# A change to a kernel

A Trainium2 kernel in raw Bass. Each change is traced through the code before it is run; then its result is given, and at the end why.

## The inputs

From the reference program:

~~~python
D_MODEL = 1024
BATCH = 1
SEQ = 128
DEPTH = 2
DEC_BATCH = 1
DEC_SEQ = 512
PAST_LEN = 128
GRID_W = 64
HEAD_DIM = 64
A_HEADS = 8
A_KV_HEADS = 2
WINDOW = 128
ATTN_BLOCK = 128
B_HEADS = 4
CONV_W = 5
GDN_CHUNK = 64
C_HEADS = 4
HGRN_CHUNK = 64
D_A = A_HEADS * HEAD_DIM
D_KV = A_KV_HEADS * HEAD_DIM
D_B = B_HEADS * HEAD_DIM
D_C = C_HEADS * HEAD_DIM
D_MIX = D_A + D_B + D_C
D_IN = (D_A + 2 * D_KV) + (4 * D_B + 4 * B_HEADS) + 5 * D_C
D_FF = 2816
N_EXPERTS = 8
TOP_K = 2
EXPERT_FF = 1024
ROPE_THETA = 10000.0
NORM_EPS = 1e-5
MASK_VALUE = -1e30
TINY = 1e-30
F32 = jnp.float32
kernel_name = 'hybrid_flow_backbone_step'
~~~

The reference program's inputs, by name, type and shape:

~~~text
x_prompt: float32 [1, 128, 1024]
x_sample: float32 [1, 512, 1024]
cache_k: float32 [1, 2, 128, 2, 64]
cache_v: float32 [1, 2, 128, 2, 64]
state_gdn: float32 [1, 2, 2, 4, 64, 64]
state_hgrn: float32 [1, 2, 2, 4, 64, 64]
c: float32 [1, 1024]
c_ctx: float32 [1024]
w_mod: float32 [2, 1024, 6144]
b_mod: float32 [2, 6144]
w_in: float32 [2, 1024, 3088]
conv_w: float32 [2, 5, 768]
attn_sink: float32 [2, 8]
gdn_a_log: float32 [2, 2, 4]
gdn_dt_bias: float32 [2, 2, 4]
gdn_norm_w: float32 [2, 64]
hgrn_lb: float32 [2, 2, 256]
hgrn_norm_w: float32 [2, 64]
w_out: float32 [2, 1024, 1024]
ln_g: float32 [2, 2, 1024]
ln_b: float32 [2, 2, 1024]
ffn_w1: float32 [1, 1024, 2816]
ffn_w3: float32 [1, 1024, 2816]
ffn_w2: float32 [1, 2816, 1024]
moe_router: float32 [1, 1024, 8]
moe_router_b: float32 [1, 8]
moe_w1: float32 [1, 8, 1024, 1024]
moe_w3: float32 [1, 8, 1024, 1024]
moe_w2: float32 [1, 8, 1024, 1024]
~~~

## The kernel

This version passes the check below. Parts that the changes do not touch are left out, as marked.

~~~python
from contextlib import ExitStack
import numpy as np
import concourse.bass as bass
from concourse import mybir
ALU = mybir.AluOpType
ACT = mybir.ActivationFunctionType
F32 = mybir.dt.float32
F16 = mybir.dt.float16
BF16 = mybir.dt.bfloat16
AX_X = mybir.AxisListType.X
P = 128
D = 1024
KT = D // P
LAT = 512
CTX = 128
NT = LAT + CTX
TT = NT // P
DEPTH = 2
HD = 64
D_IN = 3088
D_FF = 2816
NE = 8
# ... lines 23 to 26 left out
SLAB = 256
# ... lines 28 to 32 left out
SLOTS = 4
# ... lines 34 to 37 left out
ATT_SCALE = HD ** -0.5
# ... lines 39 to 41 left out
_WIDTH = [("ident", P), ("sel", 2), ("blk", P), ("rot", P), ("rev", 2 * P), ("am", 5 * P), ("tie", 64), ("mean", 1), ("tile", 17),
          ("gap", 4), ("hg", 2 * 8 * P), ("room", 2 * 8 * P), ("cos", LAT), ("sin", LAT),
          ("zero", D), ("near", 2 * 6 * 32)]
CONST_AT = {}
# ... lines 46 to 89 left out
    before = np.where(b >= a, 0.0, -1e30)
    after = np.where(b <= a, 0.0, -1e30)
# ... lines 92 to 111 left out
def psum_plan():
# ... lines 113 to 115 left out
    for l in range(DEPTH):
# ... lines 117 to 143 left out
        for u in range(UNITS):
            n, x = divmod(u, 4)
            j += [f"{2 + u % 2}:A{u}"]
            j += [f"0:E{u + 2}"] if u + 2 < UNITS else []
            j += [f"1:hk{n + 1}"] if x == 0 and n < 4 else []
# ... lines 149 to 157 stand in the diff
        while sum(":" not in (x or "") for x in names) % SLOTS:
# ... lines 159 to 165 stand in the diff
            if n == at:
                base[l] = list(turns)
        slot = turn % SLOTS
# ... lines 169 to 177 left out
def weight_plan():
# ... lines 179 to 194 left out
    plan, turns, base, split, split_base, order = {}, [0] * 3, {}, {}, {}, []
# ... lines 196 to 208 left out
    return plan, base, [n for n in names if n], split, split_base
# ... lines 210 to 214 left out
def backbone_kernel(nc, x_prompt, x_sample, cache_k, cache_v, state_gdn, state_hgrn, c, c_ctx, w_mod, b_mod, w_in,
# ... lines 216 to 218 left out
    PS, PS_BASE = psum_plan()
    WP, WP_BASE, WNAMES, SPLIT, SPLIT_BASE = weight_plan()
    SLABS = [D_FF // SLAB]
# ... lines 222 to 227 left out
    with ctx:
# ... lines 229 to 236 left out
        ADDR = {}
        def sem(name):
            return ctx.enter_context(nc.semaphore(name))
        const = sb("const", [P, NRES])
        xT = sb("xT", [P, KT, NT])
        hTf = sb("hT", [P, KT * NT])
        arena = sb("arena", [P, KT * NT + 5 * NT])
        extra = sb("extra", [P, 2560])
# ... lines 245 to 255 left out
        modT = sb("modT", [P, DEPTH, 48, 2])
# ... lines 257 to 260 left out
        lbt = sb("lbt", [P, 512])
# ... lines 262 to 265 left out
        modrow = sb("modrow", [P, 1024])
# ... lines 267 to 269 left out
        ps = ctx.enter_context(nc.psum_tensor("ps", [P, SLOTS, 1024], F32))
# ... lines 271 to 287 left out
        id16 = over("id16", [P, P], ADDR["revb"], F16)
# ... lines 289 to 297 left out
        def mem(t, at, *shape):
            v = t[:, at:at + int(np.prod(shape))]
            if len(shape) == 2:
                return v.rearrange("p (a b) -> p a b", a=shape[0])
            if len(shape) == 3:
                return v.rearrange("p (a b c) -> p a b c", a=shape[0], b=shape[1])
            return v
# ... lines 305 to 314 left out
        lnm = [mem(const, CONST_AT["hg"][0] + 32 * i, 2, KT, 2) for i in range(3)]
        lnr = mem(const, CONST_AT["hg"][0] + 96, 3, 2, KT)
        ident, blk, rot, am, tie = (cst(n) for n in ("ident", "blk", "rot", "am", "tie"))
        hT = mem(hTf, 0, KT, NT)
        h2 = parts(hTf[:, :], KT, NT)
        wr2 = parts(wr16[:, :], KT, NE)
        mean = cst("mean").broadcast_to([P, P])
# ... lines 322 to 336 left out
        lg, top, comb, first, picked, pos, runs = (mem(rts, 40 * i, TT, NE) for i in range(7))
# ... lines 338 to 354 left out
        yacc = mem(arena, 0, KT, NT)
# ... lines 356 to 362 left out
        vaf = va[:, :, :].rearrange("p t n -> p (t n)")
        osq, osqL, osqC = mem(spare, 0, 2, NT), mem(mix, 2048, 2, NT)[:, :, 0:LAT], mem(mix, 3328, 2, P)
        ors, orsL, orsC = mem(spare, 1280, NT), [mem(spare, 1280, LAT), vaf[:, 0:LAT]], mem(spare, 1792, 2, P)
        oat = [mem(spare, 1024 + P * i, P) for i in range(4)]
        oa2 = parts(hTf[:, 0:4 * NT], 4, NT)
        og2, oh2 = ([v.bitcast(F16).rearrange("p (t n) -> p t n", t=2)[:, :, i * NT:(i + 1) * NT] for i in range(2)]
# ... lines 369 to 374 stand in the diff
        TT2 = [mem(arena, 7168 + 512 * i, 2, 8, 32) for i in range(2)]
        W5 = mem(arena, 8192, 4, 32)
        CS = [mem(extra, 1024 * i, 4, 256) for i in range(2)]
        CS0, LTc = mem(extra, 2048, 256), mem(extra, 2304, 2, 4, 32)
# ... lines 379 to 406 left out
        rows = mem(extra, 1024, 3, P)
# ... lines 408 to 410 left out
        ps_full = [sem(f"ps_full{i}") for i in range(SLOTS)]
        ps_free = [sem(f"ps_free{i}") for i in range(SLOTS)]
# ... lines 413 to 424 stand in the diff
        st_full = [sem(f"st_full{i}") for i in range(3 * MQ)]
        xg_in = [sem(f"xg_in{i}") for i in range(2)]
# ... lines 427 to 433 stand in the diff
        xg16 = [xg[:, j, :].bitcast(F16) for j in range(2)]
        w13p = [[h.rearrange("p (k n) -> p k n", k=KT) for h in halves(w13[i][:, :], 4096, 4096)] for i in range(3)]
        w2p = [[h.rearrange("p (t n) -> p t n", t=2) for h in halves(w2m[i][:, :], 2048, 2048)] for i in range(2)]
        bank = [ps[:, b // 2, (b % 2) * 512:(b % 2) * 512 + 512] for b in range(8)]
# ... lines 438 to 442 left out
        class Lane:
            def __init__(self, eng, chain):
                self.eng, self.chain, self.made, self.took = eng, chain, {}, {}
            def do(self, ins, to=None):
                s = to or self.chain
                self.made[s] = self.made.get(s, 0) + 1
                ins.then_inc(sg[s], 1)
                self.eng.wait_ge(sg[s], self.made[s])
            def need(self, s, n=1):
                self.took[s] = self.took.get(s, 0) + n
                self.eng.wait_ge(sg[s], self.took[s])
            def full(self, job):
                slot, turn = PS[job]
                self.eng.wait_ge(ps_full[slot], turn + 1)
                return ps[:, slot]
            def free(self, ins, job):
                slot, turn = PS[job]
                ins.then_inc(ps_free[slot], 1)
                self.eng.wait_ge(ps_free[slot], turn + 1)
            def done(self, job):
                slot, turn = PS[job]
                self.eng.wait_ge(ps_free[slot], turn + 1)
# ... lines 465 to 476 left out
        def split_parts(what):
            region, n, _ = split_of(what)
# ... lines 479 to 492 left out
        def last_row(d):
            return P - 1 if d == 0 else 0
# ... lines 495 to 501 stand in the diff
            if n == 4:
                return None, 0, P, LAT, None, ()
# ... lines 504 to 508 left out
        def _(sp):
# ... lines 510 to 512 left out
            def first_mods(slot):
                w = w_mod[0].rearrange("(k p) n -> p k n", p=P)
                dst = ([(mem(mix, 0, KT, 1024), 0, 1024)], [(mem(hTf, 0, KT, 512), 1024, 1536)],
                       [(MOD0[6], 1536, 1792), (MOD0[7], 1792, 2048)])[slot]
                for o, a, b in dst:
                    sp.dma_start(o, w[:, :, a:b]).then_inc(w_full[slot], 64 // len(dst))
            constants(0, HEAD, "c_in")
            first_mods(0)
            for t in range(TT):
                src, r = xo[t]
# ... lines 523 to 529 stand in the diff
                    return
                l, what = last[slot]
                if what == "ffn":
                    sp.wait_ge(sg["w_lo"], SPLIT_BASE[l] + 3 * (SLABS[l] - 1) + slot + 1)
                elif what.startswith("mod"):
                    bank, turn = PS[f"{l}.mp{what[3:]}"]
                    sp.wait_ge(ps_full[bank], turn + 1)
                else:
                    sp.wait_ge(sg["w_lo"], SPLIT[f"{l}.{what}"] + 1)
            def fetch(name):
                slot, turn = WP[name]
# ... lines 541 to 570 left out
            def slab(l, w1, w3, w2, i):
                for slot, src, dst in ((0, w1, wpiece(0)), (1, w3, wpiece(1)),
                                       (2, w2, wbuf[:, 2, :].rearrange("p (t n) -> p t n", t=2))):
                    sp.wait_ge(sg["w_lo"], i * 3 + (SPLIT_BASE[l] + slot - 2))
                    sp.dma_start(dst, src).then_inc(w_full[slot], 64)
            for l in range(DEPTH):
                lo = 0 if l == 0 else WNAMES.index("1.qa0")
                for name in WNAMES[lo:WNAMES.index(f"{l}.wo3") + 1]:
                    if name == "0.wo0":
                        blank = table[:, CONST_AT["zero"][0]:CONST_AT["zero"][0] + D]
                        for j in range(MT):
                            sp.dma_start(xs_rows[j * P:(j + 1) * P, :], blank).then_inc(sg["zero_in"], 16)
                    if name == f"{l}.wo0":
# ... lines 584 to 589 stand in the diff
                        constants(HG0, HG1, "hg_in")
                    if name == f"{l}.kv":
# ... lines 592 to 612 left out
            slot, turn = PS["1.wo7"]
            sp.wait_ge(ps_full[slot], turn + 1)
            for s in range(MQ):
                if s == MQ - 1:
                    sp.wait_ge(sg["h_ready"], H_ALL)
                for p in range(3):
                    stage(slice(0, 1), s, p)
            for t in range(TT):
                slot, turn = PS[f"1.xk{t}"]
                sp.wait_ge(ps_free[slot], turn + 1)
# ... lines 623 to 651 left out
        def _(pool):
            L = Lane(pool, "pool_chain")
            g = nc.gpsimd
            def lower(l, what):
                L.need("w_hi")
                _, n, _ = split_of(what)
                L.do(g.tensor_tensor(split_parts(what)[1], wpiece(WP[f"{l}.{what}"][0], n), split_parts(what)[0],
                                     ALU.subtract), "w_lo")
            def send(l, S, dst):
                for f in range(2):
                    pool.dma_start(heads_of(dst[0, l], f), head(S, f)).then_inc(sg["out_done"], 16)
# ... lines 663 to 669 stand in the diff
                pool.dma_start(cachek[:, :], cache_k[0, l].rearrange("t g d -> t (g d)")).then_inc(sg["cache_in"], 16)
                pool.dma_start(cachev[:, :], cache_v[0, l].rearrange("t g d -> t (g d)")).then_inc(sg["cache_in"], 16)
                L.do(g.memset(mem(mix, 0, PADN), 0.0), "pad_zero")
                for what in IN_PIECES[2:]:
                    lower(l, what)
# ... lines 675 to 688 left out
                    L.do(g.tensor_tensor(oa2[1][:, t, c], oat[x % 4], oa2[0][:, t, c], ALU.subtract), "oa_lo")
# ... lines 690 to 728 left out
                        L.do(g.tensor_copy(LT[n % 3][r, :, r], TT2[n % 2][r, 1]), "tt_ready" if b == 3 else None)
# ... lines 730 to 778 left out
                L.do(g.tensor_tensor(osqL, hT[:, 6:8, 0:LAT], hT[:, 6:8, 0:LAT], ALU.mult), "o_sq")
                for what in OUT_PIECES:
                    lower(l, what)
# ... lines 782 to 787 stand in the diff
                def slab(i):
                    for j in range(3):
                        pool.wait_ge(sg["w_hi"], i * 3 + (sbase + j + 1))
                        v = parts(SPLIT_FFN[j], KT, 256)
                        g.tensor_tensor(v[1], wpiece(j), v[0], ALU.subtract).then_inc(sg["w_lo"], 1)
                    for t in range(2):
                        pool.wait_ge(sg["a_hi"], i * 2 + (A_BASE[l] + t + 1))
                        g.tensor_tensor(a2[1][:, t], gbuf[:, t], a2[0][:, t], ALU.subtract).then_inc(sg["a_lo"], 1)
# ... lines 796 to 812 left out
            for s in range(MS + 3):
# ... lines 814 to 818 left out
                if s < MS:
                    pool.wait_ge(sg["m_ahi"], s + 1)
                    g.tensor_tensor(a16[:, s % 2, 1, :], aval[:, s % 2, :], a16[:, s % 2, 0, :],
                                    ALU.subtract).then_inc(sg["m_alo"], 1)
# ... lines 823 to 834 left out
        def _(act):
# ... lines 836 to 840 left out
            def upper(l, what):
                slot, turn = WP[f"{l}.{what}"]
                _, n, before = split_of(what)
                act.wait_ge(w_full[slot], 64 * (turn + 1))
                L.do(a.activation(wpiece(slot, n), wpiece(slot, n), ACT.Copy, scale=WS))
                if before:
                    L.full(release(l, before))
                L.do(a.activation(split_parts(what)[0], wpiece(slot, n), ACT.Copy), "w_hi")
            def upper_h(l, shift, scale):
                for k in range(KT):
                    if k >= 3 and k % 2:
                        act.wait_ge(sg["h_ready"], k - 1)
                    for g_, a0, a1 in groups:
                        o = zmod[0][:, a0:a1] if k % 2 else h2[0][:, k, a0:a1]
                        L.do(a.activation(o, xT[:, k, a0:a1], ACT.Identity, scale=modT[:, l, scale + k, g_:g_ + 1],
# ... lines 856 to 861 stand in the diff
            act.dma_start(crows[0:8, :], c[0].rearrange("(k p) -> k p", p=P)).then_inc(sg["c_in"], 16)
            act.dma_start(crows[8:16, :], c_ctx.rearrange("(k p) -> k p", p=P)).then_inc(sg["c_in"], 16)
            par_in = [(rows[0:96, 0, :], b_mod.rearrange("l (t p) -> (l t) p", p=P)),
                      (rows[0:32, 1, :], ln_g.rearrange("l i (k p) -> (l i k) p", p=P)),
                      (rows[32:64, 1, :], ln_b.rearrange("l i (k p) -> (l i k) p", p=P)),
# ... lines 867 to 880 left out
            for i in range(4):
                mod_row(0, i)
            for t in range(TT):
                s = L.full(f"xt{t}")
                copy(xT[:, :, t * P:(t + 1) * P], s.rearrange("p (k i) -> p k i", k=KT), f"xt{t}")
            s = L.full("par")
# ... lines 887 to 899 stand in the diff
                    act.wait_ge(sg["out_done"], OUTS * l)
                for t in range(4):
                    if t == 2:
                        upper(l, "kv")
                    copy(qk[:, t, :], L.full(J(f"q{t}"))[:, 0:NT], J(f"q{t}"), IWS)
                upper(l, "b0")
# ... lines 906 to 938 left out
                def exps(x):
# ... lines 940 to 945 left out
                    for f in range(2):
                        ins = a.activation(S[:, f, 0:w], s[:, f, 0:w], ACT.Exp, bias=sm[:, 2 + f:3 + f],
                                           scale=ATT_SCALE if l else 1.0, accum_out=sm[:, 4 + f:5 + f])
                        L.free(ins, j) if l and f else L.do(ins)
                    L.do(a.activation(sm[:, 6:8], sm[:, 6:8], ACT.Exp), "sm_exp")
                def output(x):
                    n, t = units[x]
                    j = J(f"O{n}_{t}")
                    if x >= 4:
                        act.wait_ge(sg["oa_lo"], UNITS * l + x - 3)
# ... lines 956 to 1000 left out
                if l == 0:
                    act.wait_ge(sg["oa_lo"], UNITS)
# ... lines 1003 to 1007 left out
                act.dma_start(near.rearrange("p d v i -> p (d v i)"),
                              table[:, CONST_AT["near"][0]:NCONST]).then_inc(sg["near_in"], 16)
# ... lines 1010 to 1085 left out
                for i in range(7):
                    a_, b_, s_, p_ = i < 5, 0 < i < 6, i > 1, i < 4
# ... lines 1088 to 1118 left out
                def wide(u):
                    n, x = divmod(u, 4)
                    L.done(J(f"A{u}"))
                    s = ps[:, 2 + u % 2].rearrange("p (f i) -> p f i", f=2)[:, :, 192:320]
                    if u == 0:
                        L.need("ah_clear")
                    if n >= 2:
                        L.full(J(f"hs{n - 2}"))
                    for i, (kr, w, qr) in enumerate(wide_blocks(x // 2)):
                        L.do(a.activation(AH[n % 2][kr:kr + w, x:x + 5:4, qr:qr + w], s[kr:kr + w, :, qr:qr + w], ACT.Copy),
                             "wide_ready" if i == 2 else None)
# ... lines 1130 to 1177 left out
                L.do(a.activation(oh2[0][:, :, LAT:NT], hT[:, 6:8, LAT:NT], ACT.Copy), "om_hi")
                for what in OUT_PIECES[2:]:
                    upper(l, what)
                def norm(i):
# ... lines 1182 to 1211 stand in the diff
                    for j, (bank, k) in enumerate(((1, -2), (3, -2), (3, 0))):
                        act.wait_ge(w_full[j], i * 64 + 64 * (WP_BASE[l][j] + 1))
                        a.activation(wpiece(j), wpiece(j), ACT.Copy, scale=WS).then_inc(sg["w_scaled"], 1)
                        act.wait_ge(sg["w_scaled"], i * 3 + (3 * A_BASE[l] // 2 + j + 1))
                        act.wait_ge(ps_full[bank], i * 3 + (base[bank] + k))
                        a.activation(parts(SPLIT_FFN[j], KT, 256)[0], wpiece(j), ACT.Copy).then_inc(sg["w_hi"], 1)
                def hidden(i):
                    for t in range(2):
                        act.wait_ge(ps_full[t], i * 3 + (base[t] + 1))
                        a.activation(gbuf[:, t], ps[:, t, 0:NT], ACT.Silu, scale=IWS).then_inc(ps_free[t], 1)
                    for t in range(2):
                        act.wait_ge(ps_free[2 + t], i * 3 + (base[2 + t] + 1))
                        a.activation(a2[0][:, t], gbuf[:, t], ACT.Copy).then_inc(sg["a_hi"], 1)
                    act.wait_ge(sg["a_lo"], i * 2 + (A_BASE[l] + 2))
                weights(0)
                norm(1)
                hidden(0)
                with act.Fori(1, SLABS[0]) as s:
                    weights(s)
                    hidden(s)
                L.made["w_hi"] = sbase + 3 * SLABS[l]
                act.preload_act_table_set("natural_log_exp_and_others")
                for i, what in enumerate(("qa0", "qa1")):
                    b = 2 * i + 1
                    act.wait_ge(ps_full[b], 3 * (SLABS[l] - 1) + base[b] + 1)
                    upper(l + 1, what)
                norm(2)
            def rows_h(t):
                copy(htok[:, t, :].bitcast(F16), L.full(f"1.ht{t}").bitcast(F16), f"1.ht{t}")
            def rows_x(t):
# ... lines 1242 to 1257 stand in the diff
                    act.wait_ge(st_full[3 * (s % MQ) + p], 16 * (s // MQ + 1))
                    if s >= 3:
# ... lines 1260 to 1262 left out
                    a.activation(quarter(s, p)[0], staged(s, p), ACT.Copy, scale=WS).then_inc(sg["m_hi13"], 1)
            def upper2(s):
# ... lines 1265 to 1269 left out
                a.activation(w2p[s % 2][0], staged(s, 2), ACT.Copy, scale=WS).then_inc(sg["m_hi2"], 1)
            def gathered(j):
# ... lines 1272 to 1274 left out
                a.activation(xgT[:, j % 2, 0:KT, :], bank[4].bitcast(F16).rearrange("p (k n) -> p k n", k=KT),
                             ACT.Copy).then_inc(sg["m_xhi"], 1)
# ... lines 1277 to 1280 left out
            for s in range(MS + 3):
                if s >= 6 and s % MQ == 2:
# ... lines 1283 to 1286 left out
                    a.activation(yb[j % 2][:, 0:512], bank[6], ACT.Copy, scale=IWS).then_inc(sg["m_yact"], 1)
# ... lines 1288 to 1291 left out
                if s < MS:
# ... lines 1293 to 1295 left out
                    a.activation(sgate[:, s % 2, :], bank[s % 2][:, 0:256], ACT.Silu, scale=IWS).then_inc(sg["m_silu"], 1)
                if 0 <= s - 1 < MS:
                    upper2(s - 1)
                if s < MS:
# ... lines 1300 to 1302 left out
                    a.activation(a16[:, s % 2, 0, :], aval[:, s % 2, :], ACT.Copy).then_inc(sg["m_ahi"], 1)
            act.preload_act_table_set("natural_log_exp_and_others")
            act.wait_ge(sg["gates_ready"], 1)
            def weigh(t):
                act.wait_ge(yg_in[t], 32)
                a.activation(yg[:, 0, t, :], yg[:, 0, t, :], ACT.Identity, scale=tq[:, 1, t:t + 1]).then_inc(sg["mix_ready"], 1)
            def standard(t):
# ... lines 1310 to 1312 left out
                a.activation(st[:, 14:15], st[:, 14:15], ACT.Exp, scale=-0.5).then_inc(sg["lnr_ready"], 1)
# ... lines 1314 to 1373 left out
        def _(dve):
            L = Lane(dve, "dve_chain")
            v_ = nc.vector
            def tt(o, x, y, op, to=None, job=None):
                ins = v_.tensor_tensor(o, x, y, op)
                L.free(ins, job) if job else L.do(ins, to)
            def ts(o, x, s1, op0, s2=None, op1=ALU.bypass, to=None, job=None):
                ins = v_.tensor_scalar(o, x, s1, s2, op0, op1)
                L.free(ins, job) if job else L.do(ins, to)
            def stt(o, x, s, y, op0, op1, to=None, job=None):
                ins = v_.scalar_tensor_tensor(out=o, in0=x, scalar=s, in1=y, op0=op0, op1=op1)
                L.free(ins, job) if job else L.do(ins, to)
# ... lines 1386 to 1415 left out
            def norm(l, i):
                n, _ = norm_of(l, i)
                z, r = nbuf[l % 2], mrstd[:, :] if l % 2 else rstd
                j = f"{l}.mean{i}"
                s = L.full(j)
                def wide(v, c):
                    return v[:, c].unsqueeze(1).broadcast_to([P, KT, c.stop - c.start])
# ... lines 1423 to 1441 stand in the diff
                    ts(xT[:, k, :], xT[:, k, :], lnr[:, n, 0, k:k + 1], ALU.mult, lnr[:, n, 1, k:k + 1], ALU.add)
            def mod_chunk(l, c):
                j = f"{l}.mt{c}"
                M = modT[:, l, 8 * c:8 * c + 8, :]
                s = L.full(j)[:, 0:16].rearrange("p (t g) -> p t g", g=2)
                b = par[:, 48 * l + 8 * c:48 * l + 8 * c + 8].unsqueeze(2).broadcast_to([P, 8, 2])
# ... lines 1448 to 1455 left out
            for l in range(DEPTH):
# ... lines 1457 to 1511 left out
                def scores(x):
                    n, t = units[x]
                    _, _, w, _, m0, _ = window(n)
# ... lines 1515 to 1587 left out
                wide = lambda j: L.full(J(j)).rearrange("p (m i) -> p m i", m=8)
# ... lines 1589 to 1622 left out
                def first_tiles(n):
# ... lines 1624 to 1626 left out
                    if n >= 2:
                        dve.wait_ge(sg["tt_ready"], 5 * l + n - 1)
                        dve.wait_ge(sg["t64_ready"], 5 * l + n - 1)
# ... lines 1630 to 1670 left out
                dve.wait_ge(sg["near_in"], 16 * (l + 1))
# ... lines 1672 to 1676 left out
                for i in range(7):
                    a_, b_, s_, p_ = i < 5, 0 < i < 6, i > 1, i < 4
# ... lines 1679 to 1719 left out
                def lower(lo, o, hi):
                    L.need("om_hi")
                    tt(lo, o, hi, ALU.subtract, to="om_lo")
# ... lines 1723 to 1746 left out
                lat, last = slice(0, LAT), slice(LAT, NT)
                for t in range(2):
                    gated(hT[:, 6 + t, lat], orsL[t], gbc[:, 2 + t, lat], 2)
                for t in range(2):
                    lower(oh2[1][:, t, lat], hT[:, 6 + t, lat], oh2[0][:, t, lat])
                L.need("ah_ready", 2)
                update(SH, L.full(J("hs4")), ebl[1], J("hs4"), 4, 6)
                gated(hT[:, 6:8, last], orsC, gbc[:, 2:4, last], 2)
                lower(oh2[1][:, :, last], hT[:, 6:8, last], oh2[0][:, :, last])
# ... lines 1756 to 1761 stand in the diff
                        stt(xT[:, m, a0:a1], s[:, a0:a1], modT[:, l, 16 + m, g:g + 1], xT[:, m, a0:a1], ALU.mult, ALU.add,
                            job=J(f"wo{m}") if g else None)
# ... lines 1764 to 1767 left out
                base = PS_BASE[l]
                def slab(i):
                    for t in range(2):
                        dve.wait_ge(ps_full[2 + t], i * 3 + (base[2 + t] + 1))
                        dve.wait_ge(ps_free[t], i * 3 + (base[t] + 1))
                        v_.scalar_tensor_tensor(out=gbuf[:, t], in0=ps[:, 2 + t, 0:NT], scalar=IWS, in1=gbuf[:, t],
                                                op0=ALU.mult, op1=ALU.mult).then_inc(ps_free[2 + t], 1)
                def summed(i, m):
                    b = m % 4
                    dve.wait_ge(ps_full[b], i * 3 + (base[b] + 2 + m // 4))
                    v_.tensor_tensor(yacc[:, m], yacc[:, m], ps[:, b, 0:NT], ALU.add).then_inc(ps_free[b], 1)
                with dve.Fori(0, SLABS[0] - 1) as s:
                    slab(s)
# ... lines 1781 to 1794 stand in the diff
            def lower13(s):
                for p in range(2):
                    dve.wait_ge(sg["m_hi13"], 2 * s + p + 1)
                    q = quarter(s, p)
                    v_.scalar_tensor_tensor(out=q[1], in0=staged(s, p), scalar=WS, in1=q[0], op0=ALU.mult,
                                            op1=ALU.subtract).then_inc(sg["m_lo13"], 1)
            def lower2(s):
                dve.wait_ge(sg["m_hi2"], s + 1)
                q = w2p[s % 2]
                v_.scalar_tensor_tensor(out=q[1], in0=staged(s, 2), scalar=WS, in1=q[0], op0=ALU.mult,
                                        op1=ALU.subtract).then_inc(sg["m_lo2"], 1)
            def gathered(j):
# ... lines 1807 to 1809 left out
                v_.tensor_copy(xgT[:, j % 2, KT:2 * KT, :],
                               bank[5].bitcast(F16).rearrange("p (k n) -> p k n", k=KT)).then_inc(sg["m_xlo"], 1)
# ... lines 1812 to 1815 left out
            for s in range(MS + 3):
# ... lines 1817 to 1823 left out
                if 0 <= s - 2 < MS:
# ... lines 1825 to 1827 left out
                    v_.tensor_copy(aT[:, (s - 2) % 3, :], bank[2 + s % 2].bitcast(F16)[:, 0:512]).then_inc(sg["m_at"], 1)
# ... lines 1829 to 1857 left out
            def spread(t):
                dve.wait_ge(sg["xn_ready"], t + 1)
# ... lines 1860 to 1868 left out
        def _(pe):
            L = Lane(pe, None)
            mm_, tr_ = nc.tensor.matmul, nc.tensor.transpose
            def open_(job):
                slot, turn = PS[job]
                if turn:
                    pe.wait_ge(ps_free[slot], turn)
                return ps[:, slot]
            def close(ins, job):
                ins.then_inc(ps_full[PS[job][0]], 1)
            def piece(name):
                slot, turn = WP[name]
                pe.wait_ge(w_full[slot], 64 * (turn + 1))
                return wpiece(slot)
            def mm(o, w, x, first=True, last=True):
                return mm_(o, w, x, start=first, stop=last, skip_group_check=True)
            def wide(s, w, x, first, last):
                mm(s[:, 0:LAT], w, x[:, 0:LAT], first, last)
                return mm(s[:, LAT:NT], w, x[:, LAT:NT], first, last)
# ... lines 1888 to 1906 left out
            def by_pieces(s, w):
                for _, c in PIECES:
                    L.need("h_ready")
                    ins = []
                    for t in range(2):
                        for k in range(KT):
                            for i, o in ((0, 0), (0, 1), (1, 0)):
                                last = mm(s[t][:, c], w[i][:, k, t * P:(t + 1) * P], h2[o][:, k, c], k + i + o == 0,
# ... lines 1915 to 1961 left out
            for l in range(DEPTH):
# ... lines 1963 to 2007 left out
                def score(x):
                    n, t = units[x]
                    cache_at, band_at, w, tok, _, edge = window(n)
# ... lines 2011 to 2022 left out
                def output(x):
                    n, t = units[x]
                    cache_at, band_at, w, tok, _, _ = window(n)
# ... lines 2026 to 2205 left out
                def new_values(n):
                    j, Tt = J(f"vn{n}"), LT[n % 3]
                    L.done(J(f"t{n}_6"))
                    pe.wait_ge(sg["t6_act"], 5 * l + n + 1)
# ... lines 2210 to 2265 left out
                for i in range(7):
                    a_, b_, s_, p_ = i < 5, 0 < i < 6, i > 1, i < 4
# ... lines 2268 to 2313 left out
                def carry(n):
                    L.need("ah_ready")
                    pe.wait_ge(sg["wide_ready"], UNITS * l + 4 * n + 4)
# ... lines 2317 to 2337 left out
                for u in range(UNITS):
# ... lines 2339 to 2347 left out
                    if u >= 2:
                        pe.wait_ge(sg["wide_ready"], UNITS * l + u - 1)
# ... lines 2350 to 2378 left out
                lat, last = [slice(0, LAT)], [slice(LAT, NT)]
# ... lines 2380 to 2387 left out
                pe.wait_ge(sg["oa_lo"], UNITS * (l + 1))
                pe.wait_ge(sg["om_lo"], 5 * l + 2)
# ... lines 2390 to 2392 left out
                pe.wait_ge(sg["om_lo"], 5 * l + 4)
# ... lines 2394 to 2400 left out
                mixer(2, range(KT), lat)
                pe.wait_ge(sg["om_lo"], 5 * l + 5)
# ... lines 2403 to 2416 stand in the diff
                        close(ins, j)
                for m in range(3, KT):
                    open_(J(f"wo{m}"))
                    close(mixer(m, range(KT), lat + last), J(f"wo{m}"))
# ... lines 2421 to 2424 left out
                    if m > 4:
                        average(1, m - 2)
                average(1, 6)
                close(average(1, 7), J("mean1"))
                variance(1)
# ... lines 2430 to 2436 stand in the diff
                        pe.wait_ge(ps_free[j], i * 3 + base[j])
                        w = parts(SPLIT_FFN[j // 2], KT, 256)
                        if first and j < 2:
                            if j == 0:
                                pe.wait_ge(ps_free[1], base[1])
                                for t, ins in enumerate(by_pieces([ps[:, t] for t in range(2)], w)):
                                    ins.then_inc(ps_full[t], 1)
                            continue
                        for k in range(KT):
                            ins = three(ps[:, j], [v[:, k, (j % 2) * P:(j % 2 + 1) * P] for v in w], [v[:, k] for v in h2],
                                        k == 0, k == KT - 1)
                        ins.then_inc(ps_full[j], 1)
                    pe.wait_ge(sg["w_lo"], i * 3 + (sbase + 3))
                    w2 = parts(SPLIT_FFN[2], 2, 1024)
                    def down(m, t):
                        return three(ps[:, m % 4], [v[:, t, m * P:(m + 1) * P] for v in w2], [v[:, t] for v in a2],
                                     t == 0, t == 1)
                    pe.wait_ge(sg["a_lo"], i * 2 + (A_BASE[l] + 1))
                    for m in range(3):
                        pe.wait_ge(ps_free[m], i * 3 + (base[m] + 1))
                        down(m, 0)
                    pe.wait_ge(sg["a_lo"], i * 2 + (A_BASE[l] + 2))
                    for m in range(KT):
                        b = m % 4
                        if m >= 3:
# ... lines 2462 to 2508 stand in the diff
            def gathered(j):
                pe.wait_ge(xg_in[j % 2], 16 * (j // 2 + 1))
# ... lines 2511 to 2583 left out
~~~

## The check

Each version is built for the chip and then run in the instruction-level simulator with its race detector on. The run must end, and the outputs must be finite and agree with the reference within bounds. A version can fail by a data race, a semaphore race, a deadlock, NaN or inf, wrong values, a read of memory that it has not written, or a refusal by the build. The simulator fills memory that was never written with NaN and refuses most reads of bytes that still belong to an earlier tile. The race detector takes semaphore waits and drains, with what follows from them, as order. Queue order serves between TensorE's matmuls and transposes, except in the row-tile case below; on another engine it does not order a compute instruction's write after an earlier compute instruction's read, whatever the distance. It also counts as data races, when nothing orders them, two engines on one PSUM bank and 32-partition quadrant, reads included; two matmuls from different row tiles of one tiling mode into one bank and quadrant; and two Pool instructions in which different Q7 cores both read or both write the same 16 partitions, the cores being counted from each operand's start partition. A wait on an engine's compute instruction covers its earlier compute instructions. Most reads of SBUF or PSUM bytes last written under another tensor's name are refused, padding included.

## Change 1, to the kernel above

~~~diff
--- before.py
+++ after.py
@@ -149,9 +149,9 @@
             j += [f"1:rs{x - 1}"] if u in (1, 2) else []
             j += [f"1:hs{n - 1}"] if x == 1 and n else []
         j += ["1:rsL", "0:wo0", "1:hs4", "2:wo1", "1:rsC", "3:wo2", "1:wo3", "0:wo4", "2:wo5", "1:wo6", "0:wo7"]
-        j += ["3:mean1", "2:var1a", "1:var1b", "0:var1c"]
+        j += ["3:mean1", "2:var1a", "1:var1b", "0:var1c", "3:var1d"]
         if l % 2:
-            j += ["router", "ht0", "ht1", "ht2", "xk0", "xk1", "rank", "ht3", "ht4", "xk2", "xk3", "xk4"]
+            j += ["2:router", "1:ht0", "0:ht1", "3:ht2", "1:ht3", "0:ht4", "3:xk0", "2:rank", "1:xk1", "0:xk2", "3:xk3", "2:xk4"]
         names += [mod_job(x) if x[0] == "*" else f"{l}.{x}" for x in j]
         if l % 2:
             continue
@@ -159,7 +159,7 @@
             names.append(None)
         loops[l] = len(names)
         names += [f"{l}.ffn"] * (12 * (D_FF // SLAB))
-        names += [f"{l}.0:mean2", f"{l}.1:var2a", f"{l}.2:var2b", f"{l}.3:var2c"]
+        names += [f"{l}.0:mean2", f"{l}.1:var2a", f"{l}.2:var2b", f"{l}.3:var2c", f"{l}.0:var2d"]
     plan, turns, base, turn = {}, [0] * SLOTS, {}, 0
     for n, name in enumerate(names):
         for l, at in loops.items():
@@ -369,6 +369,8 @@
                     for v in (spare[:, 0:2 * NT], mix[:, 2048:2048 + 2 * NT]))
         def mixed(i, k):
             return oa2[i][:, k] if k < 4 else (og2, oh2)[k // 2 - 2][i][:, k % 2]
+        diag = [mem(lbt, P * i, P) for i in range(4)] + [vaf[:, P * i:P * i + P] for i in range(4)]
+        brow = extra[0:1, 0:D]
         LT = [mem(arena, 1024 * i, 8, P) for i in range(3)]
         AT = [mem(arena, 3072 + 1024 * i, 8, P) for i in range(3)]
         DM = mem(arena, 6144, 8, P)
@@ -413,12 +415,12 @@
         sg = {n: sem(n) for n in (
             "act_chain dve_chain pool_chain "
             "c_in tab_in hg_in x_in rope_in cache_in state_in out_done yt_out w_hi w_lo wr_hi wr_ready "
-            "w_scaled mod_ready x_ready hi_ready oa_lo om_hi om_lo a_hi a_lo "
+            "w_scaled mod_ready row_b hi_ready oa_lo om_hi om_lo a_hi a_lo "
             "pad_cols lb_in lb_exp h_ready pad_zero conv_done conv_silu rope_ready sm_in sm_exp prob_ready "
             "f_in f_ln lf_ready l2_sq l2_r l2_ready ab_in ab_exp la_ready "
             "eg_ready dm_in dm_exp kg_ready vb_ready kd_ready qg_ready cs_ready t_ready t_turned lt_ready "
             "hg_ready lp_hi lp_lo kk_exp kk_ready kw_ready qb_ready qe_ready ke_ready ac_ready ah_ready o_zero o_sq oc_ready oc_sq rs_ready o_ready "
-            "near_in wide_ready ltc_ready t64_clear t64_ready tt_ready t5_act t6_act ah_clear z_ready centred sq_ready rstd_ready scaled xn_ready v_in v_exp "
+            "near_in wide_ready ltc_ready t64_clear t64_ready tt_ready t5_act t6_act ah_clear centred sq_ready rstd_ready scaled xn_ready v_in v_exp "
             "g2_out zero_in id_ready x1_first x1_out picked_ready slots_ready tiles_ready gates_ready xs_out "
             "m_hi13 m_lo13 m_hi2 m_lo2 m_xt m_xhi m_xlo m_up m_silu m_act m_ahi m_alo m_turn m_at "
             "m_down m_yact m_ydve row_in xr_in mix_ready lnv_ready lnr_ready lnx_ready lnb_ready").split()}
@@ -427,7 +429,7 @@
         yg_in = [sem(f"yg_in{i}") for i in range(TT)]
         ys_out = [sem(f"ys_out{i}") for i in range(2)]
         OUTS = 16 * 6
-        H_ALL = KT + 3 * 3
+        H_ALL = KT + 3 * 4
         def halves(v, at, n):
             h = v.bitcast(F16)
             return [h[:, at * i:at * i + n] for i in range(2)]
@@ -495,7 +497,7 @@
         xo = [(x_sample, t * P) for t in range(4)] + [(x_prompt, 0)]
         yo = [(y_sample, t * P) for t in range(4)] + [(y_prompt, 0)]
         groups = ((0, 0, LAT), (1, LAT, NT))
-        PIECES = ((0, slice(0, 256)), (0, slice(256, LAT)), (1, slice(LAT, NT)))
+        PIECES = ((0, slice(0, 128)), (0, slice(128, 320)), (0, slice(320, LAT)), (1, slice(LAT, NT)))
         def norm_of(l, i):
             return (i - 1 if l == 0 else 2), (24, 32, l) if i == 1 else (0, 8, l + 1)
         def window(n):
@@ -523,7 +525,6 @@
                 sp.dma_start(xin[:, t, :], src[0, r:r + P, :]).then_inc(sg["x_in"], 16)
             constants(HEAD, HG0, "tab_in")
             first_mods(1)
-            first_mods(2)
             last = [None] * 3
             def freed(slot):
                 if last[slot] is None:
@@ -584,6 +585,8 @@
                         slot, turn = PS[f"{l}.gs4"]
                         sp.wait_ge(ps_full[slot], turn + 1)
                     fetch(name)
+                    if name == "0.qa0":
+                        first_mods(2)
                     if name == "0.b2":
                         slot, turn = PS["0.mp7"]
                         sp.wait_ge(ps_full[slot], turn + 1)
@@ -663,7 +666,7 @@
             for l in range(DEPTH):
                 lower(l, "qa0")
                 lower(l, "qa1")
-                L.need("h_ready", 6 if l else KT)
+                L.need("h_ready", 8 if l else KT)
                 if l:
                     pool.wait_ge(sg["out_done"], OUTS * l)
                 pool.dma_start(mem(arena, 4096, 2 * LAT), table[:, NRES:NRES + 2 * LAT]).then_inc(sg["rope_in"], 16)
@@ -782,6 +785,8 @@
                     if what == "wo1":
                         L.done(f"{l}.hs4")
                         send(l, SH, new_sh)
+                        if l:
+                            pool.dma_start(brow, ln_b[1, 0:1]).then_inc(sg["row_b"], 16)
                 if l % 2:
                     continue
                 base, sbase = PS_BASE[l], SPLIT_BASE[l]
@@ -856,6 +861,8 @@
                                           bias=modT[:, l, shift + k, g_:g_ + 1]), "hi_ready" if g_ and k % 2 == 0 else None)
                     if k % 2:
                         L.do(a.activation(h2[0][:, k, :], zmod[0], ACT.Copy), "hi_ready")
+                    if k == 5:
+                        upper(l, "qa1")
             def mod_row(l, i):
                 j = f"{l}.mp{i}"
                 copy(modrow[:, (i % 4) * 256:(i % 4 + 1) * 256], L.full(j)[:, 0:256], j)
@@ -887,13 +894,14 @@
             copy(par[:, 0:96], s[:, 0:96])
             copy(par[:, P:P + 124], s[:, P:P + 124])
             copy(par[:, 2 * P:2 * P + 4], s[:, 2 * P:2 * P + 4], "par")
-            for i in range(4, 8):
-                mod_row(0, i)
+            mod_row(0, 4)
+            mod_row(0, 5)
+            upper(0, "qa0")
+            mod_row(0, 6)
+            mod_row(0, 7)
             for l in range(DEPTH):
                 J = lambda name: f"{l}.{name}"
                 if l == 0:
-                    upper(l, "qa0")
-                    upper(l, "qa1")
                     L.need("mod_ready")
                     upper_h(l, 0, 8)
                 else:
@@ -1182,30 +1190,34 @@
                     z, r = nbuf[l % 2], mrstd[:, :] if l % 2 else rstd
                     at, _ = norm_of(l, i)
                     def root(v):
-                        j, c = J(f"var{i}{'abc'[v]}"), PIECES[v][1]
+                        j, c = J(f"var{i}{'abcd'[v]}"), PIECES[v][1]
                         L.free(a.activation(r[:, c], L.full(j)[:, 0:c.stop - c.start], ACT.Ln, bias=eps[:, 0:1]), j)
                         L.do(a.activation(r[:, c], r[:, c], ACT.Exp, scale=-0.5), "rstd_ready")
-                    def modulated(v):
+                    def upper_of(v):
                         g_, c = PIECES[v]
                         L.need("scaled")
-                        for k in range(KT):
+                        for k in range(KT) if v == 2 else ():
                             L.do(a.activation(z[:, k, c], xT[:, k, c], ACT.Identity, scale=lnm[at][:, 0, k, g_:g_ + 1],
                                               bias=lnm[at][:, 1, k, g_:g_ + 1]))
                         L.do(a.activation(h2[0][:, :, c], z[:, :, c], ACT.Copy), "hi_ready")
-                    for v, (_, c) in enumerate(PIECES):
-                        L.done(J(f"mean{i}")) if v == 2 else L.need("centred")
+                    def square(v):
+                        c = PIECES[v][1]
+                        L.done(J(f"mean{i}")) if v == 3 else L.need("centred")
                         L.do(a.activation(z[:, :, c], xT[:, :, c], ACT.Square), "sq_ready")
+                    square(0)
+                    square(1)
                     root(0)
+                    square(2)
                     root(1)
-                    modulated(0)
+                    upper_of(0)
+                    square(3)
                     root(2)
-                    modulated(1)
-                    modulated(2)
+                    root(3)
+                    for v in range(1, 4):
+                        upper_of(v)
                 if l % 2:
+                    L.do(a.activation(id16[:, :], ident, ACT.Copy), "id_ready")
                     norm(1)
-                    for k in range(KT):
-                        L.do(a.activation(xT[:, k, :], xT[:, k, :], ACT.Identity, scale=lnr[:, 2, 0, k:k + 1],
-                                          bias=lnr[:, 2, 1, k:k + 1]), "x_ready" if k == KT - 1 else None)
                     continue
                 base, sbase = PS_BASE[l], SPLIT_BASE[l]
                 def weights(i):
@@ -1242,16 +1254,11 @@
                 if t == 4:
                     act.wait_ge(sg["x1_first"], 16)
                 copy(x1tok[:, t % 4, :], L.full(f"1.xk{t}"), f"1.xk{t}")
-            L.do(a.activation(id16[:, :], ident, ACT.Copy), "id_ready")
-            for t in range(3):
+            for t in range(TT):
                 rows_h(t)
             L.need("v_in")
             L.do(a.activation(tq[:, 0], tq[:, 0], ACT.Exp), "v_exp")
-            for t in range(2):
-                rows_x(t)
-            rows_h(3)
-            rows_h(4)
-            for t in range(2, TT):
+            for t in range(TT):
                 rows_x(t)
             def upper13(s):
                 for p in range(2):
@@ -1423,19 +1430,29 @@
                 def scale(v):
                     c = PIECES[v][1]
                     L.need("rstd_ready")
-                    tt(xT[:, :, c], xT[:, :, c], wide(r, c), ALU.mult, to="scaled")
+                    tt(xT[:, :, c], xT[:, :, c], wide(r, c), ALU.mult, to="scaled" if v == 2 else None)
+                def modulated(v):
+                    g, c = PIECES[v]
+                    for k in range(KT):
+                        ts(z[:, k, c], xT[:, k, c], lnm[n][:, 0, k, g:g + 1], ALU.mult, lnm[n][:, 1, k, g:g + 1], ALU.add,
+                           to="scaled" if k == KT - 1 else None)
                 def lower(v):
                     c = PIECES[v][1]
                     L.need("hi_ready")
                     tt(h2[1][:, :, c], z[:, :, c], h2[0][:, :, c], ALU.subtract, to="h_ready")
                 for v, (_, c) in enumerate(PIECES):
-                    tt(xT[:, :, c], xT[:, :, c], wide(s, c), ALU.subtract, to="centred", job=j if v == 2 else None)
+                    tt(xT[:, :, c], xT[:, :, c], wide(s, c), ALU.subtract, to="centred", job=j if v == 3 else None)
                 scale(0)
+                modulated(0)
                 scale(1)
                 lower(0)
+                modulated(1)
                 scale(2)
+                scale(3)
                 lower(1)
+                modulated(3)
                 lower(2)
+                lower(3)
                 if l % 2:
                     return
                 for k in range(KT):
@@ -1756,6 +1773,8 @@
                 norm_rows(l, 1)
                 if l == 0:
                     norm_rows(l, 2)
+                for k in range(KT) if l else ():
+                    ts(diag[k], ident, lnr[:, 2, 0, k:k + 1], ALU.mult)
                 for m in range(KT):
                     s = L.full(J(f"wo{m}"))
                     for g, a0, a1 in groups:
@@ -1781,14 +1800,19 @@
                     for m in range(KT):
                         summed(s, m)
                 end = SLABS[l] - 1
+                for m in range(KT):
+                    for g, a0, a1 in groups:
+                        stt(xT[:, m, a0:a1], yacc[:, m, a0:a1], modT[:, l, 40 + m, g:g + 1], xT[:, m, a0:a1], ALU.mult, ALU.add)
                 slab(end)
                 for m in range(KT):
                     b = m % 4
-                    summed(end, m)
-                    dve.wait_ge(ps_free[b], end * 3 + base[b] + 2 + m // 4)
+                    turn = end * 3 + base[b] + 1 + m // 4
+                    dve.wait_ge(ps_full[b], turn + 1)
                     for g, a0, a1 in groups:
-                        stt(xT[:, m, a0:a1], yacc[:, m, a0:a1], modT[:, l, 40 + m, g:g + 1], xT[:, m, a0:a1], ALU.mult, ALU.add,
-                            to="z_ready" if g else None)
+                        ins = v_.scalar_tensor_tensor(out=xT[:, m, a0:a1], in0=ps[:, b, a0:a1], scalar=modT[:, l, 40 + m, g:g + 1],
+                                                      in1=xT[:, m, a0:a1], op0=ALU.mult, op1=ALU.add)
+                    ins.then_inc(ps_free[b], 1)
+                    dve.wait_ge(ps_free[b], turn + 1)
                 norm(l, 2)
             dve.wait_ge(sg["out_done"], OUTS * DEPTH)
             route(L, v_, tt, ts, stt, lambda name: f"1.{name}")
@@ -2403,14 +2427,17 @@
                 for m in range(3):
                     close(mixer(m, range(KT), last), J(f"wo{m}"))
                 def average(i, k):
-                    L.done(J(f"wo{k}")) if i == 1 else L.need("z_ready")
+                    if i == 1:
+                        L.done(J(f"wo{k}"))
+                    else:
+                        pe.wait_ge(ps_free[k % 4], 3 * (SLABS[l] - 1) + base[k % 4] + 2 + k // 4)
                     s = ps[:, PS[J(f"mean{i}")][0]]
                     return wide(s, mean, xT[:, k], k == 0, k == KT - 1)
                 def variance(i):
                     z = nbuf[l % 2]
                     for v, (_, c) in enumerate(PIECES):
                         L.need("sq_ready")
-                        j = J(f"var{i}{'abc'[v]}")
+                        j = J(f"var{i}{'abcd'[v]}")
                         s = open_(j)
                         for k in range(KT):
                             ins = mm(s[:, 0:c.stop - c.start], mean, z[:, k, c], k == 0, k == KT - 1)
@@ -2430,7 +2457,7 @@
                 if l % 2:
                     continue
                 base, sbase = PS_BASE[l], SPLIT_BASE[l]
-                def slab(i, first=False):
+                def slab(i, first=False, last=False):
                     for j in range(4):
                         if j % 2 == 0:
                             pe.wait_ge(sg["w_lo"], i * 3 + (sbase + j // 2 + 1))
@@ -2462,47 +2489,60 @@
                             pe.wait_ge(ps_free[b], i * 3 + (base[b] + 1 + m // 4))
                             down(m, 0)
                         down(m, 1).then_inc(ps_full[b], 1)
+                        if last and m == 6:
+                            open_(J("mean2"))
+                            for k in range(4):
+                                average(2, k)
                 slab(0, True)
-                with pe.Fori(1, SLABS[0]) as s:
+                with pe.Fori(1, SLABS[0] - 1) as s:
                     slab(s)
-                open_(J("mean2"))
-                for k in range(KT):
+                slab(SLABS[0] - 1, last=True)
+                for k in range(4, KT):
                     ins = average(2, k)
                 close(ins, J("mean2"))
                 variance(2)
             def to_rows_x(t):
                 s = open_(f"1.xk{t}")
                 for k in range(KT):
-                    ins = tr_(s[:, k * P:(k + 1) * P], xT[:, k, t * P:(t + 1) * P], ident)
+                    mm(s[:, k * P:(k + 1) * P], xT[:, k, t * P:(t + 1) * P], diag[k], True, False)
+                for h in range(2):
+                    ins = mm(s[:, h * 512:h * 512 + 512], ident[0:1, 0:1].broadcast_to([1, P]), brow[:, h * 512:h * 512 + 512],
+                             False, True)
                 close(ins, f"1.xk{t}")
-            L.need("h_ready", 3)
             L.need("wr_ready")
-            s = open_("1.router")
-            for t in range(TT):
+            L.need("id_ready")
+            logits = open_("1.router")
+            def routed(t):
                 for k in range(KT):
                     for a_, b_ in ((0, 0), (0, 1), (1, 0)):
-                        ins = mm(s[:, t * NE:(t + 1) * NE], h2[a_][:, k, t * P:(t + 1) * P], wr2[b_][:, k],
+                        ins = mm(logits[:, t * NE:(t + 1) * NE], h2[a_][:, k, t * P:(t + 1) * P], wr2[b_][:, k],
                                  k + a_ + b_ == 0, (k, a_) == (KT - 1, 1))
-            close(ins, "1.router")
-            L.need("id_ready")
+                return ins
             def to_rows(t):
                 s = open_(f"1.ht{t}").bitcast(F16)
                 for i in range(2):
                     for k in range(KT):
                         ins = tr_(s[:, (i * KT + k) * P:(i * KT + k + 1) * P], h2[i][:, k, t * P:(t + 1) * P], id16[:, :])
                 close(ins, f"1.ht{t}")
-            for t in range(3):
+            for t in range(2):
+                L.need("h_ready")
+                routed(t)
                 to_rows(t)
-            L.need("x_ready")
+            L.need("h_ready")
+            routed(2)
+            routed(3)
+            to_rows(2)
+            L.need("h_ready")
+            close(routed(4), "1.router")
+            to_rows(3)
+            to_rows(4)
+            pe.wait_ge(sg["row_b"], 16)
             to_rows_x(0)
-            to_rows_x(1)
             L.need("picked_ready")
             s = open_("1.rank")
             mm(s[:, 0:40], rev[:, 1], picked)
             close(mm(s[:, 40:80], mean, picked), "1.rank")
-            to_rows(3)
-            to_rows(4)
-            for t in range(2, TT):
+            for t in range(1, TT):
                 to_rows_x(t)
             for slot in range(SLOTS):
                 pe.wait_ge(ps_free[slot], PS_BASE[1][slot])
~~~

### Trace

1. The hunks, in order.
- PSUM plan: `var1d` on slot 3 and `var2d` on slot 0 are added, and the layer 1 tail jobs are pinned.
- New views: `diag` (`lbt`, `vaf`) and `brow` (`extra[0:1, 0:D]`).
- Semaphores: `x_ready` and `z_ready` go, `row_b` comes. `H_ALL` becomes KT + 12.
- `PIECES` has four entries.
- SP moves `first_mods(2)` behind the `0.qa0` fetch.
- Pool needs 8 `h_ready`, and loads `brow` at `wo1`.
- ACT: `upper` of qa0 and qa1 moves, norm is split in four, the final affine on `xT` goes, `id16` is built earlier, and the row copies are reordered.
- DVE: norm takes the modulation, `diag` is built, and the FFN tail folds `yacc` early.
- PE: `mean2` is partly inside the last slab, `to_rows_x` multiplies by `diag` and adds `brow`, and the router goes tile by tile.

2. PSUM turns in the tail. Slot 2 holds router, rank, xk4; slot 1 ht0, ht3, xk1; slot 0 ht1, ht4, xk2; slot 3 ht2, xk0, xk3. PE opens router, ht0, ht1, ht2, ht3, ht4, xk0, rank, xk1 to xk4, the same order per slot. ACT copies all `rows_h`, waits `v_in`, then copies `rows_x`. xk0 precedes rank on PE and for its slot needs only ht2 freed. Rank needs `picked_ready`, which follows the router, closed before ht3. No cycle shows in these lines.

3. Counts of `h_ready`. Layer 0 `modulate` gives 8, then three norms of 4 make 20, equal to `H_ALL` = 8 + 12. Pool's layer 1 need of 8 covers norms 1 and 2 of layer 0. The router takes four: tile 0 needs columns 0:128 (piece 0), tile 1 needs 128:256 (piece 1), tiles 2 and 3 end at 512 (piece 2), tile 4 is piece 3. Every read lies under its wait.

4. Norm handshake. DVE raises `scaled` from modulated(0), modulated(1), scale(2), modulated(3). ACT takes one each in upper_of(0..3), and its own Identity loop runs for v == 2 only. DVE's lower(0) follows scale(1), which wants the second `rstd_ready`; ACT runs root(1) before upper_of(0). scale(2) wants root(2), which ACT issues after upper_of(0) and square(3), and neither waits on scale(2). Is `z` overwritten while PE still reads the squares? modulated(v) follows root(v), which waits for the full `var` job. That wait closes it.

5. var1d shares slot 3 with mean1. DVE frees mean1 with the v == 3 subtraction, ACT's square(3) waits `L.done`, and PE's `open_` waits the same free. var2d with mean2 on slot 0 is alike.

6. FFN tail. The DVE loop runs s = 0..9, and then `yacc` is read. Is summed(9, 0) complete? PE waits for that free before m = 4 and DVE has waited for m = 4 full, so m = 0 is ordered, and m = 1..3 likewise through m = 5..7. Each `stt` after the first follows a `dve_chain` wait, which covers the earlier summed writes for m = 4..7. In the last slab the wait is 30 + base + 2 + m//4, the turn the old summed used. The frees are one per bank use, and `yacc` plus the PSUM tile times the gate gives the same sum.

7. `average(2, k)` for k = 0..3 inside the last slab waits 30 + base[k] + 2, which is DVE's free after the final `xT[:, k]`. `open_` of mean2 needs m = 4 freed, and m = 4 is already issued. m = 7 on slot 3 comes afterwards and DVE does not need it for those frees. No hang.

8. `diag`. `ts(diag[k], ident, lnr[:, 2, 0, k:k + 1], ALU.mult)` writes `lbt` and the first 512 columns of `vaf` on DVE. `orsL[1]`, the same `vaf` bytes, was read by DVE's own `gated` calls earlier. Other readers of `lbt` are in left-out lines, as is the last PE read of `extra[0:1, 0:1024]` ahead of the `brow` load. The load itself is waited at 16 on `row_b`. The row `ln_b[1, 0:1]` is [1, 1024] and fits layer 1's first norm.

9. The new transpose by hand, tile 0. `s` is one slot of 1024 fp32, two 2 KiB banks. The lines are `mm(s[:, k * P:(k + 1) * P], xT[...], diag[k], True, False)` for k = 0..7, then for h = 0, 1 a K = 1 matmul with first False over 512 columns. Algebraically the first gives xT times gain in token rows, and the second should add the bias. Do the written bits allow that addition?

10. The Trainium skill's PSUM page states that a `first_mm` matmul clears the bits of the whole 2 KiB bank in the quadrants written, and only then sets its own columns. Bank 0:
- k = 0 sets 0:128.
- k = 1 clears the bank and sets 128:256.
- k = 2 leaves only 256:384.
- k = 3 leaves only 384:512.
The data of the earlier blocks stays, but their bits are clear.

11. The bias matmul h = 0 has first False over 0:512. In 384:512 the bit is set, so it adds. In 0:384 the bits are clear, so by the same page it overwrites: the block becomes ln_b alone. Bank 1 is the same: k = 4..7 leave only 896:1024 set, and 512:896 is overwritten. All 128 partitions are written, so every quadrant behaves alike, and all five tiles do the same.

12. Does anything else catch or mask it? `mm` passes `skip_group_check=True`, so the open group draws no complaint in the printed lines. The former transposes each ended with their data and no later accumulation, so clearing did no harm there. `x1tok` copies `s` directly, so 768 of 1024 features lose the residual in every token. The results are finite. Operands are legal: SBUF fp32, moving width 512, one bank per output.

13. Other bank sharing. `routed` finishes each tile's group before the next starts, and `by_pieces` does so per piece. `wide` splits at column 512, so its two interleaved groups lie in different banks.

14. Weighing. The overwritten residual is certain on every schedule. The unseen readers of `extra`, `lbt` and the bytes under `id16` leave a possible race, but no printed line shows one. The forecast is finite, wrong outputs, from the bias rows in `to_rows_x`.

Verdict before the run: it gives wrong values (chance of passing: 4 in 100).

### Result

The version deadlocked.

~~~text
DeadlockException: Deadlock detected!
simulate(): machine quiescent with 17 timeline(s) still parked — deadlock:
  core 0 I-19033: parked on SemWait { wait: SyncWait { sync_type: semaphore, id: 194, ant_name: Some("sq_ready"), wait_mode: sem_ge_imm, wait_value: Some(1), wait_reg: None }, receive_overhead_ns: 12 }
  core 0 I-2725: parked on SemWait { wait: SyncWait { sync_type: semaphore, id: 123, ant_name: Some("w_hi"), wait_mode: sem_ge_reg, wait_value: None, wait_reg: Some("Pool_tmp_2722") }, receive_overhead_ns: 35 }
  core 0 I-30486: parked on SemWait { wait: SyncWait { sync_type: semaphore, id: 124, ant_name: Some("w_lo"), wait_mode: sem_ge_reg, wait_value: None, wait_reg: Some("SP_tmp_296") }, receive_overhead_ns: 0 }
  core 0 I-5071: parked on SemWait { wait: SyncWait { sync_type: semaphore, id: 106, ant_name: Some("ps_full3"), wait_mode: sem_ge_imm, wait_value: Some(70), wait_reg: None }, receive_overhead_ns: 8 }
  core 0 I-9318: parked on SemWait { wait: SyncWait { sync_type: semaphore, id: 195, ant_name: Some("rstd_ready"), wait_mode: sem_ge_imm, wait_value: Some(1), wait_reg: None }, receive_overhead_ns: 7 }
[cut]
~~~

## Trying a fix

The cut message likely parks ACT on ps_full3 at 70, PE on sq_ready at 1 (`variance(1)`), DVE on rstd_ready at 1 (`scale(0)`), Pool on w_hi. `weights(0)` runs before `norm(1)` and waits for slot 3 at `base[3] + 0`. Adding `3:var1d` before the loop raises `base[3]`, so 70 now counts var1d instead of mean1. var1d needs `square(3)`, which ACT issues after `weights(0)`: a cycle. The first slab must wait for one turn less, mean1; later slabs count loop turns, so 0 stays right there. An argument keeps var1d on its slot. The -2 wait now covers wo2, which needs no norm. Separately, steps 10 and 11 hold: the bias in `to_rows_x` must follow each block before the next start clears its bits.

~~~diff
--- before.py
+++ after.py
@@ -1221,6 +1221,6 @@
                     continue
                 base, sbase = PS_BASE[l], SPLIT_BASE[l]
-                def weights(i):
-                    for j, (bank, k) in enumerate(((1, -2), (3, -2), (3, 0))):
+                def weights(i, down=0):
+                    for j, (bank, k) in enumerate(((1, -2), (3, -2), (3, down))):
                         act.wait_ge(w_full[j], i * 64 + 64 * (WP_BASE[l][j] + 1))
                         a.activation(wpiece(j), wpiece(j), ACT.Copy, scale=WS).then_inc(sg["w_scaled"], 1)
@@ -1236,5 +1236,5 @@
                         a.activation(a2[0][:, t], gbuf[:, t], ACT.Copy).then_inc(sg["a_hi"], 1)
                     act.wait_ge(sg["a_lo"], i * 2 + (A_BASE[l] + 2))
-                weights(0)
+                weights(0, -1)
                 norm(1)
                 hidden(0)
@@ -2506,6 +2506,5 @@
                 for k in range(KT):
                     mm(s[:, k * P:(k + 1) * P], xT[:, k, t * P:(t + 1) * P], diag[k], True, False)
-                for h in range(2):
-                    ins = mm(s[:, h * 512:h * 512 + 512], ident[0:1, 0:1].broadcast_to([1, P]), brow[:, h * 512:h * 512 + 512],
+                    ins = mm(s[:, k * P:(k + 1) * P], ident[0:1, 0:1].broadcast_to([1, P]), brow[:, k * P:(k + 1) * P],
                              False, True)
                 close(ins, f"1.xk{t}")
~~~

ACT's third wait in the first slab falls to 69, reached when PE closes mean1, after every wo job, so the old guard on the split region returns and `norm(1)` can start. Loop iterations keep their counts. Each bias matmul now adds onto bits that its own block has just set. The remaining risk lies in code the run had not reached: the bytes under `id16`, `lbt`, `vaf` and `extra`, whose other readers are left out, and the reordered layer 1 tail. Chance of passing: 70 in 100.

The patched version failed with a data race.

~~~text
RaceCondition: Single-core race (core 0)
WRITE(wst_77) without proper synchronization with prior op WRITE(extra_53) that updates row_b to 16, but this WRITE only waited on row_b >= 0. Both are SDMA packets (numbered per (queue, engine) ring, over the whole run, in the order their producers registered them): prior is packets on SWDGE queue 0 (qPoolDynamic) engines 0,1,2,3,4,5,6,7,8,9,10,11,12,13,14,15 (#18 on engine 0); current is packets on HWDGE queue of SP (qSPDynamicHW) engines 0,1,2,3,4,5,6,7,8,9,10,11,12,13,14,15 (#184 on engine 0): different DMA queues, and nothing but a waited semaphore orders packets across queues. Remedy: wa [cut]
[cut]
~~~

### A second try, on top of the first

The run shows the first deadlock gone and another fault that it hid: layer 1 is now reached, and an SP write to `wst` races with the Pool write to `extra` that raises row_b to 16. The cut message shows that the two share bytes. Pool loads `brow`, which is `extra[0:1, 0:D]`, at `wo1`; SP's `stage` calls wait only for `1.wo7`, plus `H_ALL` for the last `s`. Neither orders them after the load, nor after the reads of `brow` that `to_rows_x` makes up to xk4. Choosing `extra` for `brow` set it off. Waiting for row_b alone would let staging destroy the row. SP must wait for PE's close of xk4, which implies row_b, wo7 and every read of `brow` and `diag`. Moving `brow` would rest on unseen overlaps.

~~~diff
--- before.py
+++ after.py
@@ -614,5 +614,5 @@
             def stage(e, s, p, fresh=None):
                 sp.dma_start(staged(s, p), expert(e, s, p), cond=fresh).then_inc(st_full[3 * (s % MQ) + p], 16)
-            slot, turn = PS["1.wo7"]
+            slot, turn = PS["1.xk4"]
             sp.wait_ge(ps_full[slot], turn + 1)
             for s in range(MQ):
~~~

All printed staging writes come after this wait, and PE closes xk4 after its row_b wait and all bias matmuls, so both the write race and the overwrite close. No cycle shows: ACT's `x1_first` wait guards the copy of xk4, not its filling, and xk3 needs only xk0 copied. The risks are a left-out part of `route` that needs SP before rank is freed, and unseen overlaps of `htok`, `x1tok` or `id16` with data still in use. Chance of passing: 66 in 100.

The patched version passed the check.

The run confirms that the patched version passes the simulator; it was not run on a chip. Both waits cure their faults, but the second adds more order than shown necessary: every staging write now follows xk4's close, also any that does not touch the bytes of `brow`. Where `wst` lies is left out, so that it shares bytes with `extra` rests on the race report. No run tested the regrouped bias matmuls alone.

## Why change 1 failed

The first rule comes from the code: a wait whose increment lies behind it never ends. Before change 1 the slot 3 jobs ended with `3:wo2`, `3:mean1`, so the entry `(3, 0)` named a job that does not depend on ACT's norm. A chip would hang too.

The second rule is the one in the Trainium skill's page on DMA: a DMA's write is ordered after an earlier DMA's write to the same bytes by a waited completion semaphore, not by the engine or queue that issues them, and these two were issued from Pool and SP. Before the change no row was loaded into `extra` at `wo1`, and the former transposes in `to_rows_x` read none, so the wait for `1.wo7` had no such load to cover. Waiting for xk4 orders staging after the load and after PE's last use of the row.

The trace in hindsight. Step 5 went wrong. It asked only whether "var1d shares slot 3 with mean1" safely, and never asked which absolute counts include the new turn. No step visited `weights(0)`; substituting the new `base[3]` there would have shown the cycle. Step 4 traced the norm handshake as if ACT had reached it. Step 14 called the wrong values certain on every schedule, though layer 0 stops first.

Step 8 looked for readers of `extra` before the `brow` load, not for writers after it. The printed staging calls behind `1.wo7` were a reason to ask what `wst` covers, though its placement is left out.

The fault of steps 9 to 12 was never run, but it stands by the code and the Trainium skill's PSUM page: 384 of 512 columns per bank would take the bias alone. The patched version does not have it, because each bias matmul directly follows the `diag[k]` matmul of its own 128 columns, before another start clears their bits.

To carry over. When a job is added to a PSUM slot just before a recorded base count, re-evaluate every wait written as base plus a constant, and check that the job it now names does not depend on work queued behind that same wait. When a new view takes old bytes, look for later writers of them as well as earlier readers.
